# A change to a kernel

A Trainium2 kernel in Tile. Each change is traced through the code before it is run; then its result is given, and at the end why.

## The inputs

From the reference program:

~~~python
D_MODEL = 1024
BATCH = 1
SEQ = 1024
DEPTH = 1
GRID_W = 64
CTX_LEN = 256
HEAD_DIM = 64
A_HEADS = 8
A_KV_HEADS = 2
A_GROUPS = A_HEADS // A_KV_HEADS
B_HEADS = 8
B_KV_HEADS = 2
B_GROUPS = B_HEADS // B_KV_HEADS
WINDOW = 128
BLOCK = 128
ROPE_THETA = 10000.0
D_FF = 2816
CONV_WIDTH = 3
LN_EPS = 1e-5
QK_EPS = 1e-6
N_MOD = 6
DEEPNORM_ALPHA = (2.0 * DEPTH) ** 0.25
DEEPNORM_BETA = (8.0 * DEPTH) ** -0.25
OFF_QA = 0
OFF_KA = OFF_QA + A_HEADS * HEAD_DIM
OFF_VA = OFF_KA + A_KV_HEADS * HEAD_DIM
OFF_QB = OFF_VA + A_KV_HEADS * HEAD_DIM
OFF_KB = OFF_QB + B_HEADS * HEAD_DIM
OFF_VB = OFF_KB + B_KV_HEADS * HEAD_DIM
OFF_GA = OFF_VB + B_KV_HEADS * HEAD_DIM
OFF_GB = OFF_GA + D_MODEL
IN_COLS = OFF_GB + D_MODEL
kernel_name = "hybrid_window_axial_gqa_convffn_dit_layer"
_drawn_inputs = setup_inputs
def setup_inputs(seed: int = 0) -> dict:
    key = jax.random.key(seed)
    ks = jax.random.split(key, 24)
    f32 = jnp.float32
    def normal(k, shape, scale):
        return jax.random.normal(k, shape, f32) * scale
    L = DEPTH
    return {
        "x": normal(ks[0], (BATCH, SEQ, D_MODEL), 1.0),
        "c": normal(ks[1], (BATCH, D_MODEL), 1.0),
        "ctx": normal(ks[2], (BATCH, CTX_LEN, D_MODEL), 1.0),
        "c_ctx": normal(ks[3], (D_MODEL,), 1.0),
        "w_mod": normal(ks[4], (L, D_MODEL, N_MOD * D_MODEL), 0.5 * D_MODEL ** -0.5),
        "b_mod": normal(ks[5], (L, N_MOD * D_MODEL), 0.02),
        "w_in": normal(ks[6], (L, D_MODEL, IN_COLS), D_MODEL ** -0.5),
        "b_in": normal(ks[7], (L, IN_COLS), 0.02),
        "attn_sink": normal(ks[8], (L, A_HEADS), 0.5),
        "q_norm_g": 1.0 + normal(ks[9], (L, HEAD_DIM), 0.05),
        "k_norm_g": 1.0 + normal(ks[10], (L, HEAD_DIM), 0.05),
        "w_branch_a": normal(ks[11], (L, A_HEADS * HEAD_DIM, D_MODEL), (A_HEADS * HEAD_DIM) ** -0.5),
        "w_branch_b": normal(ks[12], (L, B_HEADS * HEAD_DIM, D_MODEL), (B_HEADS * HEAD_DIM) ** -0.5),
        "w_out": normal(ks[13], (L, D_MODEL, D_MODEL), DEEPNORM_BETA * D_MODEL ** -0.5),
        "ln1_g": 1.0 + normal(ks[14], (L, D_MODEL), 0.05),
        "ln1_b": normal(ks[15], (L, D_MODEL), 0.02),
        "w_up": normal(ks[16], (L, D_MODEL, 2 * D_FF), D_MODEL ** -0.5),
        "conv_w": normal(ks[17], (L, CONV_WIDTH, 2 * D_FF), CONV_WIDTH ** -0.5),
        "conv_b": normal(ks[18], (L, 2 * D_FF), 0.02),
        "w_down": normal(ks[19], (L, D_FF, D_MODEL), DEEPNORM_BETA * D_FF ** -0.5),
        "ln2_g": 1.0 + normal(ks[20], (L, D_MODEL), 0.05),
        "ln2_b": normal(ks[21], (L, D_MODEL), 0.02),
    }
def setup_inputs(seed=0):
    import zlib
    import numpy as np
    out = dict(_drawn_inputs(seed))
    spreads = {}
    factors = {'ctx': 8.0,
     'c_ctx': 4.175,
     'b_mod': 6.204,
     'b_in': 8.0,
     'attn_sink': 8.0,
     'q_norm_g': 8.0,
     'k_norm_g': 8.0,
     'w_branch_a': 3.036,
     'ln1_b': 2.857,
     'conv_b': 8.0,
     'ln2_b': 2.756}
    for name, (base, spread) in spreads.items():
        noise = np.random.default_rng([zlib.crc32(name.encode()), seed]).standard_normal(out[name].shape)
        drawn = base * np.exp(spread * noise) if base else spread * noise
        out[name] = jnp.asarray(drawn.astype(out[name].dtype))
    for name, factor in factors.items():
        out[name] = (out[name] * factor).astype(out[name].dtype)
    return out
~~~

## The kernel

This version passes the check below. Parts that the changes do not touch are left out, as marked.

~~~python
from contextlib import ExitStack
import concourse.bass as bass
import concourse.tile as tile
from concourse import mybir
from concourse._compat import with_exitstack
F32 = mybir.dt.float32
R32 = mybir.dt.float32r
AF = mybir.ActivationFunctionType
ALU = mybir.AluOpType
AX = mybir.AxisListType
P = 128
D = 1024
T = 1024
NC = 256
KT = 8
NT = 8
HD = 64
NK = T + NC
# ... lines 19 to 70 left out
):
    nc = tc.nc
    PSUM = bass.MemoryType.PSUM
    def split(src, hi, lo, hi_eng, lo_eng):
        if hi_eng is nc.scalar:
            nc.scalar.copy(hi, src)
# ... lines 77 to 88 left out
    ident = ctile([P, P], F32, "ident")
    identr = ctile([P, P], R32, "identr")
# ... lines 91 to 94 left out
    sinkb = ctile([P, 8], F32, "sinkb")
# ... lines 96 to 101 left out
    pqs, nqs = (cvt[:, n * 64:n * 64 + 64].rearrange("p (a b) -> p a b", b=8) for n in (0, 1))
    onec = ctile([P, 1], F32, "onec")
    onesf = ctile([P, P], F32, "onesf")
    mhalf = ctile([P, 8], F32, "mhalf")
    nc.vector.memset(onec, 1.0)
# ... lines 107 to 124 left out
    maskr = qp.tile([P, 2, P], R32, tag="mask", name="maskr")
# ... lines 126 to 129 left out
    ropet = ht("ropet", (P, 2, NT, HD))
# ... lines 131 to 136 left out
    def wsplit(wr, nm, le="vector"):
        wh = ph1.tile([P, 512], R32, tag="wp", name=f"wh{nm}", bufs=8)
        wl = ph1.tile([P, 512], R32, tag="wp", name=f"wl{nm}", bufs=8)
# ... lines 140 to 148 left out
    def spread_load(src, n, engs):
        rows[n] = ht(f"row{n}")
        hput(f"row{n}")
# ... lines 152 to 160 left out
    def mod(w, row, bias, o):
        nc.vector.tensor_tensor_reduce(out=w, in0=w, in1=row, scale=1.0, scalar=bias, op0=ALU.mult, op1=ALU.add,
# ... lines 163 to 189 left out
    def modulate(k):
        last = k + 1 == KT
        if k:
            if not last:
                w0.append([ph1.tile([P, 512], R32, tag="wp", name=f"w{a}qb{k + 1}", bufs=8) for a in "hl"])
                nc.scalar.copy(w0[-1][0], wr1[k + 1])
            if k > 1:
                product(1, k)
        hh = hTp.tile([P, T], R32, tag="hT", name=f"hh{k}", bufs=16)
        hl = hTp.tile([P, T], R32, tag="hT", name=f"hl{k}", bufs=16)
# ... lines 200 to 206 left out
        if k == 0:
            product(1, 0)
            w = [ph1.tile([P, 512], R32, tag="wp", name=f"w{a}qb0", bufs=8) for a in "hl"]
# ... lines 210 to 230 left out
    nc.scalar.activation(negsink[:, 0:1], onec, AF.Silu)
# ... lines 232 to 236 left out
    acc = [acc_tile(f"q1acc{t}") for t in range(NT)]
    for _ in range(NWARM):
# ... lines 239 to 265 left out
    def constants():
# ... lines 267 to 271 left out
        nc.sync.dma_start(ident, ident_in)
        nc.sync.dma_start(mtmp[:, 0:2 * P], mask_in)
        nc.sync.dma_start(sinkb, sink.partition_broadcast(P))
        nc.sync.dma_start(ln1c, ln1)
        nc.sync.dma_start(ln2c, ln2)
    def prepare():
        nc.vector.tensor_scalar(out=gcol[:, 0], in0=gcol[:, 0], scalar1=0.125, scalar2=None, op0=ALU.mult)
        nc.vector.tensor_copy(maskr.rearrange("p a b -> p (a b)"), mtmp[:, 0:2 * P])
        nc.vector.tensor_copy(identr, ident)
        nc.vector.tensor_scalar(out=negsink, in0=sinkb, scalar1=-1.0, scalar2=None, op0=ALU.mult)
    def bc(ap, H):
        return ap.unsqueeze(1).to_broadcast([P, H, HD])
    def rope(eng, dst, src, H, cs, sn, nm, t1=None, t2=None):
# ... lines 285 to 304 left out
    def rms_scale(x3, H, nm, sq, ss=None, late=False):
# ... lines 306 to 315 left out
        nc.gpsimd.tensor_tensor(out=ss, in0=ss, in1=mhalf[:, 0:H], op=ALU.pow)
    def rms_apply(x3, H, ss):
        nc.vector.tensor_tensor(out=x3, in0=x3, in1=ss.unsqueeze(2).to_broadcast([P, H, HD]), op=ALU.mult)
    def q_evac(br, t, acc, bias):
        if t % 2 == 0:
            Q[br, t] = ht(f"Q{br}_{t}", (P, 2, 512))
        qq = Q[br, t - t % 2]
        q = qq[:, t % 2]
        if br == 0:
            nc.vector.scalar_tensor_tensor(out=q, in0=acc, scalar=0.125, in1=bias, op0=ALU.mult, op1=ALU.add)
        else:
            nc.vector.tensor_tensor(out=q, in0=acc, in1=bias, op=ALU.add)
    def qtile(br, t):
        return Q[br, t - t % 2][:, t % 2]
    def qpost(br, t):
        q = qtile(br, t)
        q3 = q.rearrange("p (h d) -> p h d", d=HD)
        if br == 0:
            def r0():
                rope(nc.gpsimd if t % 3 == 2 else nc.vector, q, q, 8, ropec[:, t], ropes[:, t], f"q0_{t}")
            return [r0]
        st = {}
        def s1():
            st["tb"] = ph1.tile([P, 2, HD], F32, tag="tb", name=f"tbq{t}", bufs=4)
            gfold(st["tb"], 0, t, nc.gpsimd)
            rms_square(q3, sqq[0][:, t % 2])
        def s1b():
            rms_scale(q3, 8, f"q{t}", sqq[0][:, t % 2], pqs[:, t], True)
            if t == NT - 1:
                sqq.clear()
                hput("sqq")
        def s1c():
            rms_power(pqs[:, t], 8)
            nc.gpsimd.tensor_scalar(out=nqs[:, t], in0=pqs[:, t], scalar1=-1.0, scalar2=0.0, op0=ALU.mult, op1=ALU.add)
        def s2():
            tb = st["tb"]
            rope(nc.gpsimd if t % 3 == 2 else nc.vector, q, q, 8, tb[:, 0], tb[:, 1], f"q1_{t}")
        return [s1, s1b, s1c, s2]
    sqq = [ht("sqq", (P, 2, 512))]
    for t in range(NT):
        q_evac(1, t, acc[t], bias_qb)
    KL, KC, VT = [], [], []
    def kv_alloc():
        KL.extend(ht(f"KL{h}", dt=R32) for h in range(4))
        KC.append(ht("KC", (P, 4, NC), R32))
        VT.extend(ht(f"VT{t}", (P, 2, 4, P), R32) for t in range(5))
    def kv_post(t, kv):
        st = {}
        kb = kv[:, 128:256].rearrange("p (h d) -> p h d", d=HD)
        def s1():
            vt = VT[t // 2][:, t % 2]
            v3 = kv[:, 256:512].rearrange("p (h d) -> p h d", d=HD)
            nc.scalar.copy(vt[:, :, 0:HD], v3)
            tp = pw(f"ktp{t}")
            st["tp"] = tp = [tp[:, n * P:(n + 1) * P] for n in range(4)]
            st["ss"] = rms_scale(kb, 2, f"k{t}", tp[3])
            if t < NT:
                st["tb"] = ph1.tile([P, 2, HD], F32, tag="tb", name=f"tbk{t}", bufs=4)
                gfold(st["tb"], 1, t, nc.vector)
                rope(nc.vector, kv[:, 0:128], kv[:, 0:128], 2, ropec[:, t], ropes[:, t], f"ka{t}", tp[0], tp[1])
            nc.gpsimd.tensor_tensor(out=vt[:, :, HD:P], in0=v3, in1=vt[:, :, 0:HD].bitcast(F32), op=ALU.subtract)
        def s2():
            rms_apply(kb, 2, st["ss"])
            tp = st["tp"]
            if t < NT:
                tb = st["tb"]
                rope(nc.vector, kv[:, 128:256], kv[:, 128:256], 2, tb[:, 0], tb[:, 1], f"kb{t}", tp[2], tp[3])
            else:
                nc.gpsimd.tensor_tensor(out=kb, in0=kb, in1=bc(gcol[:, 1], 2), op=ALU.mult)
            st["ks"] = ks = pw(f"ks{t}", (P, 4, P), R32)
            k3 = kv[:, 0:256].rearrange("p (h d) -> p h d", d=HD)
            split(k3, ks[:, :, 0:HD], ks[:, :, HD:P], nc.vector, nc.vector)
        def s3():
            ks = st["ks"]
            tr = acc_tile(f"ktr{t}", R32).rearrange("p (h q) -> p h q", h=4)
            for h in range(4):
                nc.tensor.transpose(tr[:, h], ks[:, h], identr)
            if t < NT:
                for h in range(4):
                    (nc.vector.tensor_copy if t == NT - 1 else nc.scalar.copy)(KL[h][:, t * P:(t + 1) * P], tr[:, h])
            else:
                nc.scalar.copy(KC[0][:, :, (t - NT) * P:(t - NT + 1) * P], tr)
        return [s1] + [lambda: None] * GAP + [s2, s3]
    class Unit:
        def __init__(self, br, i, g):
            self.br, self.i, self.g = br, i, g
            self.id = f"{br}_{i}_{g}"
            if br == 1:
                self.k0, self.w, self.nc_ = 0, T, 2
                self.kt = list(range(10))
            else:
# ... lines 407 to 413 stand in the diff
            qs = qp.tile([P, 4, P], R32, tag="qs", name=f"qs{nm}", bufs=1)
            split(q3, qs[:, :, 0:HD], qs[:, :, HD:P], nc.gpsimd, nc.gpsimd)
            tr = (mk or pt_tile)(f"qtr{nm}", R32)
            for h in range(4):
                nc.tensor.transpose(tr[:, h * P:(h + 1) * P], qs[:, h], identr)
            q1 = qp.tile([P, 512], R32, tag="q1", name=f"q1{nm}", bufs=2)
            q2 = qp.tile([P, 512], R32, tag="q2", name=f"q2{nm}", bufs=2)
            nc.scalar.copy(q1, tr)
            nc.sync.dma_start(q2[0:HD].bitcast(F32), q1[HD:P].bitcast(F32))
            nc.sync.dma_start(q2[HD:P].bitcast(F32), q1[0:HD].bitcast(F32))
            self.q = q1, q2
        def qk(self, o, h, ks, stop=True):
            hs = slice(h * P, (h + 1) * P)
            nc.tensor.matmul(o, self.q[0][:, hs], ks, start=True, stop=False)
            nc.tensor.matmul(o, self.q[1][:, hs], ks, start=False, stop=stop)
        def begin(self):
            self.nm = small(f"nm_{self.id}", (P, 4))
            self.sm = small(f"sm_{self.id}", (P, 4))
            self.other = negsink[:, self.g * 4:self.g * 4 + 4]
        def qscale(self, t):
            return t[:, self.i, self.g * 4:self.g * 4 + 4]
        def lat(self, h):
            kh = self.br * 2 + self.g
            s = None if self.w == 256 and h in S1 else s_tile(f"s{self.id}_{h}")
            if s is None:
                s = pt_tile(f"s{self.id}_{h}")
                self.qk(s[:, 0:256], h, KL[kh][:, self.k0:self.k0 + 256], False)
                if self.i == 0:
                    nc.tensor.matmul(s[:, 128:256], identr, maskr[:, 1], start=False, stop=True)
                else:
                    nc.tensor.matmul(s[:, 0:128], identr, maskr[:, 0], start=False, stop=True)
                self.qk(s[:, 256:512], h, KC[0][:, kh])
                o = s
            elif self.br == 1:
                for c in (0, 512):
                    self.qk(s[:, c:c + 512], h, KL[kh][:, c:c + 512])
                o = s
            else:
                w = self.w
                l = s[:, 512 - w:512]
                self.qk(l, h, KL[kh][:, self.k0:self.k0 + w], False)
                if w == 384:
                    nc.tensor.matmul(l.rearrange("p (a b) -> p a b", b=P)[:, 0::2, :], identr, maskr,
                                     start=False, stop=True)
                elif self.i == 0:
                    nc.tensor.matmul(l[:, 128:256], identr, maskr[:, 1], start=False, stop=True)
                else:
                    nc.tensor.matmul(l[:, 0:128], identr, maskr[:, 0], start=False, stop=True)
                self.qk(s[:, 512:512 + NC], h, KC[0][:, kh])
# ... lines 463 to 481 stand in the diff
            for n, h in enumerate((h0, h0 + 1)):
# ... lines 483 to 490 stand in the diff
        def rows(self):
            tr = pt_tile(f"str{self.id}")
            nc.tensor.transpose(tr[0:4, 0:P], self.sm, ident)
            self.rb = att.tile([P, 2, P], F32, tag="rb", name=f"rb{self.id}", bufs=2)
            row = self.rb[0:4, 0]
            if self.br:
                nc.vector.reciprocal(row, tr[0:4, 0:P])
            else:
                nc.scalar.copy(row, tr[0:4, 0:P])
            dn = dpool.tile([4, P], F32, tag=f"dn{self.id}", name=f"dn{self.id}")
            tokens.append(f"dn{self.id}")
            nc.sync.dma_start(dn, row)
            for a in range(2):
                nc.sync.dma_start(self.rb[a * HD:(a + 1) * HD],
                                  dn.rearrange("(b a) q -> a b q", a=2)[a].partition_broadcast(HD))
        def score_steps(self):
            steps = [lambda h=h: self.lat(h) for h in range(4)]
            if not self.br:
                return steps + [self.norm]
            steps.insert(2, lambda: self.cxp(2))
# ... lines 511 to 530 stand in the diff
                if pooled:
                    rw = side_tile()
                    nc.scalar.copy(rw, tr)
                    split(rw, hi, lo, nc.gpsimd, nc.gpsimd)
                else:
                    nc.scalar.copy(hi, tr)
                    nc.vector.tensor_tensor(out=lo, in0=tr, in1=hi.bitcast(F32), op=ALU.subtract)
                parts[n] = hi, lo
                return pooled
            def av_step(n):
                first = self.left == len(kt)
                self.left -= 1
                if first:
                    self.av = ps2.tile([P, 512], F32, tag="av", name=f"av{nm}")
                hi, lo = parts.pop(n)
                v = VT[kt[n] // 2][:, kt[n] % 2, vh]
                nc.tensor.matmul(self.av, v, hi, start=first, stop=False)
                nc.tensor.matmul(self.av, v, lo, start=False, stop=self.left == 0)
            def out_step():
                av = self.av
                up = att.tile([HD, 512], F32, tag="up", name=f"up{nm}", bufs=1)
                ot = att.tile([P, 2, P], F32, tag="ot", name=f"ot{nm}", bufs=1)
                if last:
                    low = av
                    nc.scalar.copy(up, av[HD:P])
                else:
                    low = side_tile()
                    nc.scalar.copy(low, av)
                    nc.gpsimd.tensor_scalar(out=up, in0=low[HD:P], scalar1=1.0, scalar2=0.0, op0=ALU.mult, op1=ALU.add)
                oe = nc.gpsimd if (self.br or self.i >= NT - 2) and not last else nc.vector
                for h in range(2):
                    oe.tensor_tensor(out=ot[h * HD:(h + 1) * HD],
                                     in0=low[0:HD].rearrange("p (a b q) -> p a b q", b=2, q=P)[:, :, h],
                                     in1=up.rearrange("p (a b q) -> p a b q", b=2, q=P)[:, :, h], op=ALU.add)
                (nc.vector if last else nc.gpsimd).tensor_tensor(out=ot, in0=ot, in1=self.rb, op=ALU.mult)
                hf = self.i // 4
                qs = slice((self.i % 4) * P, (self.i % 4 + 1) * P)
                split(ot, otile(self.br, hf, 0, self.g)[:, :, qs], otile(self.br, hf, 1, self.g)[:, :, qs],
                      *((nc.scalar, nc.vector) if last else (nc.gpsimd, nc.gpsimd)))
            def step(ns):
                pooled = [tr_step(n) for n in ns]
                for n, pl in zip(ns, pooled):
                    clk[0] += 1
                    avq.append((self, n, clk[0] + LAG[self.br] + (PLAG[self.br] if pl else 0)))
                    av_issue()
            self.left = len(kt)
            self.av_step, self.out_step = av_step, out_step
            g = 1 + self.br
            steps = [lambda n=n: step(range(n, n + g)) for n in range(0, len(kt), g)]
            steps.insert(3 if self.br else 2 if self.i else len(steps), self.rows)
            return steps
    tokens = []
    adds = []
    sd = {}
    def wd_sums(n, j0, j1):
        def a(r, c):
            return w_dn[c * NH + j0:c * NH + j1][:, :, 4 * r:4 * r + 4].rearrange("n p f q -> p n (f q)")
        def put(key, src, *more):
            tag = tokens.pop()
            t = dpool.tile([P, j1 - j0, HALF], F32, tag=tag, name=f"sd{key}_{j0}")
            for j in range(j0, j1):
                sd[key, j] = t[:, j - j0]
            sd[key] = t
            nc.sync.dma_start(t, src)
            adds.extend((t, m) for m in more)
        if n == 0:
            put(1, a(1, 0), a(1, 1))
            put(3, a(0, 0), a(1, 0))
        elif n == 1:
            put(2, sd[1], a(0, 0))
        else:
            put(4, sd[2], a(0, 1))
    units = [Unit(br, i, g) for br in (0, 1) for i in range(NT) for g in range(2)]
    groups = [("ka", w_kv, [0, 1, 2, 3, 4]), ("kb", w_kv, [5, 6, 7, 8, 9]), ("qa", w_qa, [0, 1, 2, 3]),
              ("qb", w_qa, [4, 5, 6, 7])]
    ready = {}
    rawq, rawt, raws = [], {}, [0, 0]
    def fetch_raw():
        while raws[0] < len(rawq) and raws[0] - raws[1] < RAWB:
            gi, k, a = key = rawq[raws[0]]
# ... lines 611 to 619 left out
            if NT in tiles:
                cx = ph1.tile([P, NC], F32, tag="cx", name=f"cx{k}", bufs=2)
                nc.sync.dma_start(cx, ctxT[k])
            rawt[key] = wr, cx
    def prefetch(gi, k):
        if gi == "g":
            hs = []
            for a in (0, 1):
                if (gi, k, a) not in rawt:
                    fetch_raw()
                hs.append(wsplit(rawt.pop((gi, k, a))[0], f"g{k}_{a}", "gpsimd"))
                raws[1] += 1
            ready[gi, k] = hs
            return
        nm, src, tiles = groups[gi]
# ... lines 635 to 639 left out
        if cx is not None:
            nc.scalar.activation(cx, cx, AF.Identity, bias=modx[:, k:k + 1], scale=modx[:, 8 + k:9 + k])
            c = [ph1.tile([P, NC], R32, tag="ch", name=f"c{a}{k}", bufs=4) for a in "hl"]
# ... lines 643 to 657 left out
    def mods(us):
        span[0] += us
        while done[0] < min(int(total * span[0] / span[1] + 0.01), total):
            col, row, o = late[done[0]]
            fetch()
            mod(fetched[done[0]], row, bmc[:, col:col + 1], o)
# ... lines 664 to 686 left out
    queue = [qpost(1, t) for t in range(NT)]
# ... lines 688 to 704 left out
        if gi is not None:
            order += [(gi, k) for k in range(KT)]
    rawq += [(gi, k, a) for gi, k in order for a in ((0, 1) if gi == "g" else (0,))]
    fetch_raw()
    for _ in range(WRING // 2):
        fetch()
    constants()
    bias_qa = bias_tile(b_qa, "bias_qa")
    ahead = [2 if gi in (0, 2, 3) else 4 for gi, _ in order]
    span[1] = sum(6 * KT if gi == "g" else 1.5 * len(groups[gi][2])
                  for gi, _ in order[:order.index((0, KT - 1)) + 1])
    nxt = 0
    for n, (gi, k) in enumerate(order):
        if (gi, k) == (0, 0):
            loads.close()
            bias_kv = bias_tile(b_kv, "bias_kv")
        if gi != "g":
            fetch_raw()
        while nxt < len(order) and sum(ahead[n:nxt + 1]) <= 8:
            prefetch(*order[nxt])
            nxt += 1
        if gi == "g":
            for hf in (0, 1):
                last = gate(k, hf)
                mods(3 * KT)
                if not turn[0]:
                    prepare()
                    nc.vector.tensor_scalar(out=bias_qa, in0=bias_qa, scalar1=0.125, scalar2=None, op0=ALU.mult)
                side_step()
                if hf == 0:
                    fetch_raw()
            continue
        nm, src, tiles = groups[gi]
        if k == 0:
            acc = {t: acc_tile(f"acc{nm}{t}") for t in tiles}
            slow[0] = gi > 1
        w, c = ready.pop((gi, k))
        for t in tiles:
            if t < NT:
                s = slice(t * P, (t + 1) * P)
                a = hT[k][0][:, s], hT[k][1][:, s]
            else:
                s = slice((t - NT) * P, (t - NT + 1) * P)
                a = c[0][:, s], c[1][:, s]
            mm3(acc[t], a, w, k == 0, k == KT - 1)
        mods(1.5 * len(tiles))
        if k == KT - 1:
            for t in sorted(tiles, key=lambda t: (t < NT, t)):
                if gi < 2:
                    kv = ph1.tile([P, 512], F32, tag="kv", name=f"kv{t}", bufs=KVB)
                    nc.vector.tensor_tensor(out=kv, in0=acc[t], in1=bias_kv, op=ALU.add)
                    queue.append(kv_post(t, kv))
                else:
                    q_evac(0, t, acc[t], bias_qa)
                    queue.append(qpost(0, t))
            if gi == 0:
                queue += [[lambda u=u: units[u].qprep(acc_tile)] for u in (0, 1)]
        elif not slow[0] or k % 2:
            side_step()
    while queue or flight:
        side_step()
    hput("ropet")
    zero = ph1.tile([P, 4], F32, tag="zero", name="zero")
    nc.vector.tensor_scalar(out=zero, in0=last[:, 0:4], scalar1=-(2.0 ** 100), scalar2=None, op0=ALU.min)
    nc.scalar.activation(zero, zero, AF.Exp)
    hTp.release()
    ph1.release()
    ps1.release()
    opool = tc.alloc_tile_pool(name="opool", bufs=1, side="left", reuse_waits="tile")
    O = {}
    def otile(br, hf, hl, g):
        key = br, hf, hl, g
        if key not in O:
            O[key] = opool.tile([P, 2, HALF], R32, tag="O", name="O%d%d%d%d" % key, bufs=12)
        return O[key]
    att = tc.alloc_tile_pool(name="att", bufs=1, side="right", reuse_waits="tile")
    ps2 = tc.alloc_tile_pool(name="ps2", bufs=1, space=PSUM, reuse_waits="tile")
    def pt_tile(name, dt=F32):
        return ps2.tile([P, 512], dt, tag="pt", name=name, bufs=3)
    def s_tile(name):
# ... lines 785 to 792 stand in the diff
        turn[0] ^= 1
        return side[:, turn[0]]
    def small(name, shape):
        return att.tile(list(shape), F32, tag=name.split("_")[0], name=name,
                        bufs=4)
    avq = []
    clk = [0]
    def av_issue(flush=False):
        while avq:
            u = avq[0][0]
            c = [e for e in avq if e[0] is u and (flush or e[2] <= clk[0])]
            if not c:
                return
            e = min(c, key=lambda e: e[2])
            avq.remove(e)
            u.av_step(e[1])
            if u.left == 0:
                u.out_step()
    bT = {}
    def branch_steps(br, wsrc, halves, wpool, engs, f2s=range(4)):
        steps = []
        w = {}
        def ld(f, key):
            r = wpool.tile([P, 4, P], F32, tag="wraw", name=f"rwb{br}_{key}", bufs=2)
            nc.sync.dma_start(r, wsrc[f // 2][:, (f % 2) * 4:(f % 2) * 4 + 4])
            if br and f % 2:
                both = ht(f"wf{f}", (P, 2, 512), R32)
                h, l = (both[:, a].rearrange("p (a b) -> p a b", b=P) for a in (0, 1))
            else:
                h, l = (wpool.tile([P, 4, P], R32, tag=f"w{a}", name=f"{a}wb{br}_{key}", bufs=1) for a in "hl")
            split(r, h, l, *engs)
            w[f] = h, l
        def grp(f, hf, mk):
            if (br, f) not in bT:
                bT[br, f] = ht(f"bT{br}_{f}")
            b = bT[br, f][:, hf * HALF:(hf + 1) * HALF]
            nc.sync.dma_start(b, sgd[br * KT + f][:, hf * HALF:(hf + 1) * HALF])
            wh, wl = w[f]
            ps = mk(f"b{br}_{f}_{hf}")
            for j in range(4):
                a = O[br, hf, 0, j // 2][:, j % 2], O[br, hf, 1, j // 2][:, j % 2]
                mm3(ps, (wh[:, j], wl[:, j]), a, j == 0, j == 3)
            nc.vector.tensor_tensor(out=b, in0=ps, in1=b, op=ALU.mult)
        fs = [f for f2 in f2s for f in (2 * f2, 2 * f2 + 1)]
        steps.append(lambda: [ld(f, f"{f}_{halves[0]}") for f in fs[:1 + br]])
        for n, f in enumerate(fs):
            for hf in halves:
                mk = s_half if br and f % 2 and hf else pt_tile
                steps.append(lambda f=f, hf=hf, mk=mk: grp(f, hf, mk))
            if n + 1 + br < len(fs):
                steps.append(lambda f=fs[n + 1 + br]: ld(f, f"{f}_{halves[0]}"))
        return steps
    def done(br, i, g):
        if g and i % 2:
            hput(f"Q{br}_{i - 1}")
        if g and i == NT - 1:
            hput(f"KL{br * 2}", f"KL{br * 2 + 1}")
    fill = []
    nu = len(units)
    vq = []
    for u in range(nu + 1):
        vs, fs = [], []
        while vq and (vq[0] <= u - VL or vq[0] >= 16 or u >= 17):
            vs += units[vq.pop(0)].value_steps()
        ss = []
        if u < nu:
            ss = units[u].score_steps()
            if u + 2 < nu:
                ss.append(units[u + 2].qprep)
        if u == 31:
            first = branch_steps(1, w_b, (0, 1), att, (nc.gpsimd, nc.gpsimd), (0,))
            first[0]()
        for hf, (u0, u1) in enumerate(FILL):
            if u == u0:
                fill += branch_steps(0, w_a, (hf,), att, (nc.gpsimd, nc.gpsimd))
                ends = [n * (u1 - u0) / len(fill) for n in range(len(fill))]
            if u0 <= u < u1:
                fs = [fill.pop(0) for e in ends if u - u0 <= e < u - u0 + 1]
        if u < nu:
            ss = [units[u].context] + ss
# ... lines 873 to 876 left out
        for _, st_ in sorted(seq, key=lambda e: e[0]):
# ... lines 878 to 890 left out
    def weight(src, nm, n=8, tag="w", he=None, le=None, rtag="raw"):
# ... lines 892 to 897 left out
        if tag is None:
            h, l = (ht(f"{a}{nm}", (P, n, P), R32) for a in "hl")
        else:
            pool = wq if tag == "w" else post
            h, l = (pool.tile([P, 8, P], R32, tag=tag, name=f"{a}{nm}", bufs=4)[:, 0:n] for a in "hl")
# ... lines 903 to 911 left out
    att.release()
# ... lines 913 to 946 left out
    def merge(f, parts=(slice(0, T),)):
        m = bT[0, f]
        mh, ml = ht(f"mh{f}", dt=R32), ht(f"ml{f}", dt=R32)
# ... lines 950 to 957 left out
    for f in range(2, KT):
# ... lines 959 to 962 left out
        for hs in halves:
            n = HALF * len(hs)
            b = bT[1, f][:, hs[0] * HALF:hs[0] * HALF + n]
            ps = big(f"b1_{f}") if len(hs) == 2 else sml(f"b1_{f}_{hs[0]}")
            for j in range(4):
                k = (f % 2) * 4 + j
                for m, hf in enumerate(hs):
# ... lines 970 to 972 left out
        merge(f, [slice(hs[0] * HALF, (hs[-1] + 1) * HALF) for hs in halves])
# ... lines 974 to 987 left out
    def diag(cols, n, nm):
        dg = tm(f"dg{nm}", w=HALF).rearrange("p (a b) -> p a b", b=P)
        nc.vector.tensor_tensor(out=dg[:, 0:n], in0=ident.unsqueeze(1).to_broadcast([P, n, P]),
# ... lines 991 to 1021 left out
    def ln_steps(zs, zq, s, nm, emit, first, gap, gap1, gap2, each, pm=2, order=range(KT)):
# ... lines 1023 to 1026 left out
        def stat_mm(t):
# ... lines 1028 to 1032 left out
            nc.tensor.matmul(st[:, t:t + 1], zs[:, ts], onec, start=True, stop=True)
            nc.tensor.matmul(st[:, n + t:n + t + 1], zq[:, ts], onec, start=True, stop=True)
# ... lines 1035 to 1049 left out
        def cast():
# ... lines 1051 to 1056 left out
            nc.scalar.copy(mean, bcs[1])
# ... lines 1058 to 1082 left out
    def emit1(f, s):
# ... lines 1084 to 1086 left out
        if c.start == 0:
            tp["B", f, hf] = ht(f"B{f}_{hf}", (P, 2, HALF), R32)
# ... lines 1089 to 1110 left out
    def build(k):
        (b11, b21), (b12, b22) = [[z[:, a] for a in (0, 1)] for z in (zt_[k, 0], tp["v", k])]
        st = {}
        def parts(a, e):
            for p in "hl":
                tp[a + p, k] = ht(f"T{a}{p}_{k}", (P, 2, HALF), R32)
            nc.scalar.copy(tp[a + "h", k], st[a])
# ... lines 1118 to 1140 left out
    def ring(name, shape, dt=R32, which=None):
# ... lines 1142 to 1144 left out
    def wring(src, nm, n=8, le=None, which=None):
# ... lines 1146 to 1150 left out
    def up_weights(j, gv, which=None):
# ... lines 1152 to 1192 left out
    def dload(p, k, mk):
# ... lines 1194 to 1196 left out
        pool, tag, bufs = (post, "raw", 3) if n < 3 else (*xs[n - 3], 1)
# ... lines 1198 to 1203 left out
        h, l = (mk(f"{a}d{p}_{k}", (P, 2, HALF), R32) for a in "hl")
# ... lines 1205 to 1328 left out
        (a11, a12), (_, a22) = [[r[:, 4 * n:4 * n + 4].rearrange("p a b -> p (a b)") for n in (0, 1)]
                                for r in wraw[j]]
# ... lines 1331 to 1339 left out
    def pairs(j, *names):
        for n in names:
# ... lines 1342 to 1345 left out
            t = wtile[j, n] = pool.tile([P, 2, HALF], R32, tag=tag, name=f"w{n}_{j}", bufs=4)
# ... lines 1347 to 1356 left out
    def up_tile(j):
# ... lines 1358 to 1364 left out
        nc.scalar.copy(pe, a)
# ... lines 1366 to 1368 left out
        nc.scalar.copy(uv[:, hihalf], c)
# ... lines 1370 to 1378 left out
        nc.scalar.copy(ug[:, lohalf], a)
# ... lines 1380 to 1426 left out
    d3, evict, after = [], [], []
# ... lines 1428 to 1463 left out
    for p in (1, 6, 2, 7, 4, 5):
# ... lines 1465 to 1474 left out
        def ev(f, o, p=p):
            if p == 1:
                nc.scalar.copy(u2[f], o)
# ... lines 1478 to 1513 left out
    nc.vector.tensor_scalar(out=pr[0][:, 3, 0:P], in0=ident, scalar1=ln2c[:, 3:4], scalar2=None, op0=ALU.mult)
# ... lines 1515 to 1523 left out
    def tok(f):
        z, g = zv(f, s), pr[f // 4][:, f % 4]
        if f == 4:
            nc.tensor.matmul(st[:, 0:2 * nt], ident, zero4[:, 0:2 * nt], start=True, stop=True)
        for t in range(nt):
            ts = slice(t * P, (t + 1) * P)
            nc.tensor.matmul(st[:, t:t + 1], z[:, ts], onec, start=False, stop=True, skip_group_check=True)
        for t in range(nt):
# ... lines 1532 to 1535 left out
            else:
                nc.tensor.transpose(o, g[:, ts], ident)
        for t in range(nt):
            ts = slice(t * P, (t + 1) * P)
            nc.tensor.matmul(st[:, nt + t:nt + t + 1], pr[2 + f // 4][:, f % 4, ts], onec, start=False, stop=True,
# ... lines 1541 to 1604 left out
def _arrange(i):
# ... lines 1606 to 1623 left out
    def pair(w):
# ... lines 1625 to 1640 left out
    a = dict(
        xT=A(x.T).reshape(KT, P, T),
        ctxT=A(ctx.T).reshape(KT, P, NC),
# ... lines 1644 to 1658 left out
        w_a=A(pair(np.asarray(i["w_branch_a"])[0])),
        w_b=A(pair(np.asarray(i["w_branch_b"])[0])),
# ... lines 1661 to 1668 left out
        rope_c=A(cs.reshape(NT, P, HD).transpose(1, 0, 2)),
        rope_s=A(sn.reshape(NT, P, HD).transpose(1, 0, 2)),
# ... lines 1671 to 1697 left out
~~~

## The check

Each version is built for the chip and then run in the instruction-level simulator with its race detector on. The run must end, and the outputs must be finite and agree with the reference within bounds. A version can fail by a data race, a semaphore race, a deadlock, NaN or inf, wrong values, a read of memory that it has not written, or a refusal by the build. The simulator fills memory that was never written with NaN and refuses most reads of bytes that still belong to an earlier tile. Tile gives a tile its slot at its first write; tiles of one tag take their slots in the order in which the code first writes them, while other ready work may be reordered; a deadlock over slots is found when the kernel is built. The race detector takes semaphore waits and drains, with what follows from them, as order. Queue order serves between TensorE's matmuls and transposes, except in the row-tile case below; on another engine it does not order a compute instruction's write after an earlier compute instruction's read, whatever the distance. It also counts as data races, when nothing orders them, two engines on one PSUM bank and 32-partition quadrant, reads included; two matmuls from different row tiles of one tiling mode into one bank and quadrant; and two Pool instructions in which different Q7 cores both read or both write the same 16 partitions, the cores being counted from each operand's start partition. A wait on an engine's compute instruction covers its earlier compute instructions. Most reads of SBUF or PSUM bytes last written under another tensor's name are refused, padding included.

## Change 1, to the kernel above

~~~diff
--- before.py
+++ after.py
@@ -407,7 +407,7 @@
                 w = [j for j in (i - 1, i, i + 1) if 0 <= j < NT]
                 self.k0, self.w, self.nc_ = w[0] * P, len(w) * P, 1
                 self.kt = w + [8, 9]
-            self.pc = {}
+            self.n = br * 2 * NT + i * 2 + g
         def qprep(self, mk=None):
             nm = self.id
             q3 = qtile(self.br, self.i)[:, self.g * 256:(self.g + 1) * 256].rearrange("p (h d) -> p h d", d=HD)
@@ -463,19 +463,19 @@
                 o = s[:, 512 - w:512 + NC]
             hs = slice(h, h + 1)
             if self.br:
-                p = self.pc[h]
-                row, out = p, p[:, 0:T]
+                row, out = self.p[:, h, 0:NK], self.p[:, h, 0:T]
             else:
                 n = self.w + NC
-                if h % 2 == 0:
-                    self.pair = p_tile(f"p{self.id}_{h}").rearrange("p (a b) -> p a b", a=2)
-                    nc.gpsimd.tensor_scalar(out=self.pair[:, :, n], in0=sinkb[:, self.g * 4 + h:self.g * 4 + h + 2], scalar1=-1.0,
+                if h == 0:
+                    nc.gpsimd.tensor_scalar(out=self.p[:, :, n], in0=sinkb[:, self.g * 4:self.g * 4 + 4], scalar1=-1.0,
                                             scalar2=0.0, op0=ALU.mult, op1=ALU.add)
-                row, out = (self.pair[:, h % 2, 0:m] for m in (n + 1, n))
+                row, out = (self.p[:, h, 0:m] for m in (n + 1, n))
             nc.vector.tensor_scalar(out=out, in0=o, scalar1=self.qscale(nqs)[:, hs] if self.br else -1.0,
                                     scalar2=self.other[:, hs], op0=ALU.mult, op1=ALU.min, accum_out=self.nm[:, hs])
             nc.scalar.activation(row, row, AF.Exp, bias=self.nm[:, hs], scale=-1.0, accum_out=self.sm[:, hs])
-            self.pc[h] = row
+            if h == 3:
+                self.bits = p_tile(self, f"pb{self.id}", R32)
+                nc.scalar.copy(self.bits[:, 3, NK + 1:NK + 2], onec)
         def cxp(self, h0):
             kh = self.br * 2 + self.g
             s = pt_tile(f"sx{self.id}_{h0}")
@@ -483,8 +483,7 @@
                 self.qk(s[:, n * NC:(n + 1) * NC], h, KC[0][:, kh])
             for n, h in enumerate((h0, h0 + 1)):
                 hs = slice(h, h + 1)
-                self.pc[h] = p = p_tile(f"p{self.id}_{h}")[:, 0:NK]
-                nc.vector.tensor_scalar(out=p[:, T:NK], in0=s[:, n * NC:(n + 1) * NC], scalar1=self.qscale(nqs)[:, hs],
+                nc.vector.tensor_scalar(out=self.p[:, h, T:NK], in0=s[:, n * NC:(n + 1) * NC], scalar1=self.qscale(nqs)[:, hs],
                                         scalar2=FBIG, op0=ALU.mult, op1=ALU.min, accum_out=self.other[:, hs])
         def norm(self):
             nc.vector.reciprocal(self.sm, self.sm)
@@ -511,20 +510,20 @@
             return steps
         def context(self):
             self.begin()
+            self.p = p_tile(self, f"p{self.id}")
             if self.br:
                 self.other = small(f"nmc_{self.id}", (P, 4))
                 self.cxp(0)
-        def pslice(self, h, n):
-            return self.pc[h][:, n * P:(n + 1) * P]
         def value_steps(self):
             nm, kt = self.id, self.kt
             vh = self.br * 2 + self.g
             last = self.id == f"1_{NT - 1}_1"
             parts = {}
             def tr_step(n):
-                tr = pt_tile(f"ptr{nm}_{n}")
+                tr = pt_tile(f"ptr{nm}_{n}", R32)
                 for h in range(4):
-                    nc.tensor.transpose(tr[:, h * P:(h + 1) * P], self.pslice(h, n), ident)
+                    nc.tensor.transpose(tr[:, h * P:(h + 1) * P], self.bits[:, h, n * P:(n + 1) * P], identr)
+                tr = tr.bitcast(F32)
                 hi = att.tile([P, 512], R32, tag="pth", name=f"pth{nm}_{n}", bufs=4)
                 lo = att.tile([P, 512], R32, tag="ptl", name=f"ptl{nm}_{n}", bufs=4)
                 pooled = n in POOL_LO[self.br] and not last and (self.br or 2 <= 2 * self.i + self.g < 2 * NT - 3)
@@ -785,8 +784,8 @@
         return ps2.tile([P, T], F32, tag="s", name=name, bufs=2)
     def s_half(name):
         return s_tile(name)[:, 0:HALF]
-    def p_tile(name):
-        return att.tile([P, NK + 2], F32, tag="p", name=name, bufs=8)
+    def p_tile(u, name, dt=F32):
+        return att.tile([P, 4, NK + 2], dt, tag=f"p{u.n % 2}", name=name, bufs=1)
     side = ht("side", (P, 2, 512))
     turn = [0]
     def side_tile():
~~~

### Trace

1. The diff, hunk by hunk.
- Hunk 1, `Unit.__init__`: the dict `self.pc` goes; `self.n = br * 2 * NT + i * 2 + g` is added, 0..31.
- Hunk 2, `lat`: scores go into `self.p[:, h]`; the sink column is written once for four heads at `h == 0`; at `h == 3` a new R32 tile `self.bits`, named `pb{id}`, is taken from the same tag and ScalarE writes one column of it.
- Hunk 3, `cxp`: writes `self.p[:, h, T:NK]` and no longer takes a tile.
- Hunk 4, `context` takes `self.p`; `pslice` goes; `tr_step` transposes from `self.bits` with `identr` into an R32 `pt` PSUM tile, then bitcasts it to F32.
- Hunk 5, `p_tile`: shape `[P, 4, NK + 2]`, tag `p0` or `p1`, `bufs=1`, in place of tag `p` with 8 slots.

2. Space. Before: 8 × 1282 × 4 = 41024 bytes per partition. After: 2 tags × 4 × 1282 × 4 = 2 × 20512 = 41024 bytes. `bits` has 4-byte elements and the same shape, so a tag's size stays at 20512. The PSUM tile `ptr` is still 512 × 4 bytes, one bank. Nothing grows.

3. Indices into `self.p`. Is every access inside a row of 1282 columns?
- Branch 0, `i = 0`: `w = 256`, `n = 512`; the sink goes to column 512, `out` is 0:512, `row` is 0:513.
- Branch 0, `i = 3`: `w = 384`, `n = 640`; column 640, `row` 0:641.
- The Pool write has `out=self.p[:, :, n]`, shape [128, 4] with step 1282, and `sinkb[:, g*4:g*4+4]`, columns 0:4 or 4:8 of 8. Both start at partition 0 in SBUF, so each Q7 core keeps to its own 16 partitions.
- Branch 1: `cxp(0)` in `context` writes T:NK of heads 0 and 1; `steps.insert(2, lambda: self.cxp(2))` puts heads 2 and 3 before `lat(2)`. Each `row` of 0:1280 is therefore fully written under `p{id}` before its Exp.
All in range.

4. Slot order on tag `p0`. Units 0, 2, 4, … have even `n`. The tiles in code order are `p0_0_0`, `pb0_0_0`, `p0_1_0`, `pb0_1_0`, and so on, on one slot. `pb0_0_0` gets the slot at `nc.scalar.copy(self.bits[:, 3, NK + 1:NK + 2], onec)`. That needs `p0_0_0` released, which depends on all its accessors. Does any accessor of `self.p` come after that copy? The last is the Exp of `h == 3`, the instruction just before it on ScalarE. The transposes no longer name `self.p`, and `norm` touches only `self.sm`. The hand-over from `p` to `pb` forms no cycle, and the release orders the copy after the Exp.

5. The next hand-over: `p` of unit u+2 waits for the release of `pb` of unit u, that is for all transposes of unit u. Could this close a cycle? Value steps of unit v are traced in trip `u` once `vq[0] <= u - VL or vq[0] >= 16 or u >= 17`. For branch 1, taking `vq` to receive a unit at the end of its own trip, unit 16's transposes fall in trip 17 and `p` of unit 18 is first written in trip 18. For branch 0 the lag is `VL`. Its value, the append to `vq` and the merge of `vs` and `ss` (lines 873 to 890) are left out. The old ring gives a bound: a branch 0 unit took two tiles of 8, so four units could be live, and now only two can. With `VL = 1`, unit 0's transposes are in trip 1 and unit 2's first write in trip 2, which fits. With `VL = 2`, unit 2's Pool write waits for unit 0's transposes traced in the same trip, while unit 2's `qk` matmuls hold `s` tiles until VectorE can write `self.p`. The transposes need `pt` slots (`bufs=3`). `lat` takes one only when `self.w == 256 and h in S1`, and unit 2 has `i = 1`, `w = 384`. A cycle is possible for a longer lag, but the printed lines do not establish one.

6. The new name. Who writes the bytes of `pb0_0_0` under that name before the first read? The only writer is the ScalarE copy to head 3, column NK + 1 = 1281. That is element 3 × 1282 + 1281 = 5127, bytes 20508 to 20511 of each partition, the last word of the tile.
The reads are `self.bits[:, h, n * P:(n + 1) * P]`:
- Unit 0, `kt = [0, 1, 8, 9]`, `n = 0`, `h = 0`: elements 0..127, bytes 0..511. Not written as `pb0_0_0`.
- Unit 0, `n = 3`, `h = 3`: elements 3846 + 384 = 4230 to 4357. Not written either.
- Unit 31, `n = 9`, `h = 3`: columns 1152..1279, elements 4998..5125, two short of 5127.
No read ever touches the one written column. With one slot per tag, `bits` lies on the bytes of `self.p`, and the change relies on this aliasing to read the exponentials as R32. Those bytes were last written by `nc.scalar.activation(row, row, AF.Exp, ...)` under the name `p0_0_0`. The check refuses most reads of bytes last written under another tensor's name, and most reads of bytes that belong to an earlier tile. The first transpose of unit 0 is such a read on every schedule.

7. Legality of the new operands. The transpose has an R32 SBUF input, `identr` in R32 and an R32 PSUM output. The Trainium skill, "PSUM — Partial Sum Buffer", states that a transpose writes its input dtype uncast and that PSUM writes need a 4-byte dtype; both hold. `pt_tile(name, dt)` accepts the dtype. The writer under the name `pb` is a ScalarE copy with R32 output, so the tile's only producer has the tile's dtype, which appears to be the purpose of that copy. Whether the build examines that each read range of an R32 operand has a producer, the Trainium skill does not say. After `tr = tr.bitcast(F32)`, `nc.scalar.copy(hi, tr)` and the VectorE subtract read PSUM at 4-byte alignment with one PSUM input, `hi.bitcast(F32)` being in SBUF.

8. Ordering around the new copy and the bank. The transposes read other columns of `bits` than the copy writes, but the tile has no address before its first write, so they follow it. On the `ptr` bank, the VectorE subtract reads `hi`, which the ScalarE copy produces, so the two PSUM readers are ordered by that dependency, and both follow the four transposes. The removed per-pair Pool writes carried only the slot waits of the old tag `p`; the single write at `h == 0` carries the wait on the release of the previous `pb`. No unordered pair shows.

9. Weighing. A build refusal or a slot deadlock would be met before the run, but step 5 depends on an unprinted lag and step 7 found no illegal operand. The read in step 6 is certain: the first transpose of unit 0 takes bytes 0..511 of `pb0_0_0`, which were last written as `p0_0_0`. On the chip the aliasing might return the right numbers, but the simulator should stop there. The forecast is a refused read of another tile's data, with a deadlock or refusal at build as the lesser alternatives.

Verdict before the run: it reads memory that it has not written, or goes out of bounds (chance of passing: 3 in 100).

### Result

The version failed with a data race.

~~~text
RaceCondition: Single-core race (core 0)
READ(pb0_0_0_3085) without proper synchronization with prior op WRITE(p0_0_0_3051) which is DVE instruction #442, but this READ is only synchronized with DVE instructions through #441.
Prior Instruction I-3067 : DVE TensorScalarPtr wait:S[PE_49]>=1478 out=[dt.float32@p0_0_0_3051_set+1282:[[5128, 128], [1, 512]], dt.float32@nm_0_0_0_3049_set+1:[[4, 128], [1, 1]]] in=[dt.float32@s0_0_0_1_3061_set:[[512, 128], [1, 512]], -1, dt.float32@negsink_63_set+1:[[8, 128], [1, 1]]] op0=AluOpType.mult reverse0=False op1=AluOpType.min reverse1=False apply_transpose=False is_tensor_scalar_addr=False is_scalar_tensor_tensor=False is_tensor_tensor_scan=False negate_second_output=False  update:S[DVE_49]++1
Current Instruction I-3106 :  PE Matmult out=[dt.float32r@ptr0_0_0_0_3104_set+128:[[512, 128], [1, 128]]] in=[dt.float32r@identr_59_set:[[128, 128], [1, 128]], dt.float32r@pb0_0_0_3085_set+1282:[[5128, 128], [1, 128]]] start_tensor_calc=True stop_tensor_calc=True is_transpose=True tile_size=(128, 128) tile_position=(0, 0) 
~~~

## Why change 1 failed

Another version passed the same check. Against the failing version:

~~~diff
--- before.py
+++ after.py
@@ -396,6 +396,7 @@
             else:
                 nc.scalar.copy(KC[0][:, :, (t - NT) * P:(t - NT + 1) * P], tr)
         return [s1] + [lambda: None] * GAP + [s2, s3]
+    data = mybir.DependencyInfo(mybir.DependencyClass.Sync, mybir.DependencyReason.DATA)
     class Unit:
         def __init__(self, br, i, g):
             self.br, self.i, self.g = br, i, g
@@ -475,7 +476,7 @@
             nc.scalar.activation(row, row, AF.Exp, bias=self.nm[:, hs], scale=-1.0, accum_out=self.sm[:, hs])
             if h == 3:
                 self.bits = p_tile(self, f"pb{self.id}", R32)
-                nc.scalar.copy(self.bits[:, 3, NK + 1:NK + 2], onec)
+                self.owner = nc.scalar.copy(self.bits[:, 3, NK + 1:NK + 2], onec).ins.name
         def cxp(self, h0):
             kh = self.br * 2 + self.g
             s = pt_tile(f"sx{self.id}_{h0}")
@@ -522,7 +523,8 @@
             def tr_step(n):
                 tr = pt_tile(f"ptr{nm}_{n}", R32)
                 for h in range(4):
-                    nc.tensor.transpose(tr[:, h * P:(h + 1) * P], self.bits[:, h, n * P:(n + 1) * P], identr)
+                    i = nc.tensor.transpose(tr[:, h * P:(h + 1) * P], self.bits[:, h, n * P:(n + 1) * P], identr)
+                    tc.add_manual_dep(i.ins, self.owner, data, reason="the row's words are read under another type")
                 tr = tr.bitcast(F32)
                 hi = att.tile([P, 512], R32, tag="pth", name=f"pth{nm}_{n}", bufs=4)
                 lo = att.tile([P, 512], R32, tag="ptl", name=f"ptl{nm}_{n}", bufs=4)
~~~

`self.bits` aliases the slot of `self.p`. Its only writer, `nc.scalar.copy(self.bits[:, 3, NK + 1:NK + 2], onec)`, touches element 5127, which no transpose reads, so the reads of `self.bits[:, h, n * P:(n + 1) * P]` get no wait on that copy, nor, as the message shows, on head 1's VectorE write into `self.p`. The message names the pair: I-3106 reads `pb0_0_0` at +1282 (head 1, columns 0:128), while I-3067, head 1's `tensor_scalar` into `p0_0_0` at +1282, is DVE #442 and TensorE has waited only through #441. The rule comes from the check and the message: only semaphore waits and drains order two engines. The original read `self.pslice(h, n)`, the tile the Exp wrote, a tracked dependency.

The repair records the copy as `self.owner` and adds a `Sync` edge from each transpose with `tc.add_manual_dep`. The copy takes the slot after the release of `p`, so it follows the four Exps; a wait on it covers them and the VectorE writes they read. This cures the race.

The Trainium skill, "Trainium Architecture — The Big Picture", states that engines synchronize only through semaphores, so a chip could transpose stale or pre-Exp bytes (not run).

The cross-name read remains in the passing version and was not refused; the printed lines do not show why.

The trace in hindsight. Step 8 went wrong: "the tile has no address before its first write, so they follow it." It took slot assignment, a build-time scheduling event, for a run-time wait. Step 6 had already found "No read ever touches the one written column"; with no overlapping write, the printed code gives these reads no wait on the writers of their bytes, and the transposes no longer name `self.p`, as step 4 noted. "No unordered pair shows" is therefore false.

Step 6 held that the check refuses this read "on every schedule", and step 9 called it "certain" and had the simulator stop there. It was not refused: the message names head 1 (`ptr0_0_0_0` at +128), so head 0's transpose likely ran unrefused, and the passing version keeps the same aliased reads. Step 9, relying on step 8, left a data race out of its alternatives.

The possible slot cycle of step 5 did not occur; the passing version has the same `p0`/`p1` tags. The counts in steps 2, 3 and 6 (41024, 5127, 4230 to 4357, 4998 to 5125) hold.

To carry over. When a second tile aliases a slot to read another tile's bytes under a new dtype, check for each reader which semaphore wait orders it after the writers of those bytes. A token write to columns the reader never touches claims the slot but need not give the reader a wait.
